# A change to a kernel

A Trainium2 kernel in Tile. Each change is traced through the code before it is run; then its result is given, and at the end why.

## The inputs

From the reference program:

~~~python
D_MODEL = 1024
BATCH = 1
SEQ = 256
DEPTH = 1
CHUNK = 64
MIX_WIDTH = D_MODEL
GLA_HEADS = 4
GLA_DV = (MIX_WIDTH // 2) // GLA_HEADS
GLA_DK = GLA_DV // 2
GLA_GATE_RANK = 16
GLA_GATE_NORM = 16.0
RET_HEADS = 4
RET_DV = (MIX_WIDTH // 2) // RET_HEADS
RET_DK = RET_DV // 2
ROPE_BASE = 10000.0
N_EXPERTS = 32
TOP_K = 4
D_FF = D_MODEL
SWIGLU_ALPHA = 1.702
SWIGLU_LIMIT = 7.0
MOE_BLOCK = 256
LN_EPS = 1e-5
MAX_STREAM_OFFSET = 4096
DEEPNORM_ALPHA = (2.0 * DEPTH) ** 0.25
DEEPNORM_BETA = (8.0 * DEPTH) ** -0.25
PROJ_SIZES = (GLA_HEADS * GLA_DK, GLA_HEADS * GLA_DK, GLA_HEADS * GLA_DV, GLA_HEADS * GLA_DV, GLA_GATE_RANK,
              RET_HEADS * RET_DK, RET_HEADS * RET_DK, RET_HEADS * RET_DV, RET_HEADS * RET_DV)
PROJ_WIDTH = sum(PROJ_SIZES)
VALUE_BLOCKS = (2, 7)
kernel_name = 'hybrid_gla_retention_moe_deepnorm'
_first_inputs = setup_inputs
_narrow_inputs = setup_inputs
~~~

The reference program's inputs, by name, type and shape:

~~~text
x: float32 [1, 256, 1024]
positions: int32 [1, 256]
ln_in_g: float32 [1024]
ln_in_b: float32 [1024]
w_in: float32 [1, 1024, 3088]
gla_gate_w: float32 [1, 16, 256]
gla_gate_b: float32 [1, 256]
gla_norm_g: float32 [1, 128]
ret_norm_g: float32 [1, 512]
ret_norm_b: float32 [1, 512]
w_out: float32 [1, 1024, 1024]
ln1_g: float32 [1, 1024]
ln1_b: float32 [1, 1024]
router_w: float32 [1, 1024, 32]
router_b: float32 [1, 32]
moe_w1: float32 [1, 32, 1024, 2048]
moe_b1: float32 [1, 32, 2048]
moe_w2: float32 [1, 32, 1024, 1024]
moe_b2: float32 [1, 32, 1024]
ln2_g: float32 [1, 1024]
ln2_b: float32 [1, 1024]
~~~

## The kernel

This version passes the check below. Parts that the changes do not touch are left out, as marked.

~~~python
import math
from contextlib import ExitStack
import numpy as np
import concourse.bass as bass
import concourse.tile as tile
from concourse import mybir
from concourse.bass import ds
from concourse.masks import make_identity
from concourse._compat import with_exitstack
F32 = mybir.dt.float32
F32R = mybir.dt.float32r
I32 = mybir.dt.int32
U8 = mybir.dt.uint8
AF = mybir.ActivationFunctionType
ALU = mybir.AluOpType
AX = mybir.AxisListType
P = 128
D = 1024
S = 256
KC = D // P
NT = S // P
CH = 64
NCH = S // CH
E = 32
CAP = 64
EPS = 1e-5
ALPHA = 2.0 ** 0.25
BIG = 3.0e38
SIGM = "sigmoid_and_others"
WARM = 44
NS = 20
WH, WL = 3, 2
EXPLN = "natural_log_exp_and_others"
GIN, BIN, G1, B1, G2, B2, RG, RB, GG, IVF, SGN, NROW = 0, 8, 16, 24, 32, 40, 48, 52, 56, 57, 58, 59
@with_exitstack
def tile_layer(ctx: ExitStack, tc: tile.TileContext, x, positions, rows_d, bc_d, gate_d, w_in, wglr_d,
               w_out, rw_d, router_b, bias_d, moe_w1, moe_w2, out):
    nc = tc.nc
    V, A, G, T = nc.vector, nc.scalar, nc.gpsimd, nc.tensor
    def pool(stack, name, bufs=1, **kw):
        return stack.enter_context(tc.tile_pool(name=name, bufs=bufs, **kw))
    const = pool(ctx, "const")
# ... lines 43 to 45 left out
    hl = pool(late, "hl", side="right")
    def bank(tag, name):
        return psum.tile([P, 512], F32, tag=tag, name=name, bufs=4 if tag == "h" else 2)
    def slot(i, name, dt=F32):
        if i == NS:
            return const.tile([P, 2048], dt, tag="tokA", name=name)
        return slots_pool.tile([P, 2048], dt, tag=f"s{i}", name=name)
    def cut(tl, sizes, kinds):
        res_, at = [], 0
        for n, kd in zip(sizes, kinds):
            v = tl[:, at:at + n]
            at += n
            res_.append(v if kd is None else v.rearrange(kd[0], **kd[1]))
        assert at <= 2048
        return res_
    CT = ("p (c t) -> p c t", dict(c=2))
    def granule(i, src, k, n, name):
        g = slot(i, name).rearrange("p (k n) -> p k n", k=k)
        nc.sync.dma_start(g, src.rearrange("(k p) n -> p k n", p=P))
        return g
    def preload(table, after):
        with tc.issue_after(after.ins):
            A.preload_act_table_set(table)
    xt = const.tile([P, NT, D], F32, name="xt", tag="tokA")
    for t in range(NT):
        nc.sync.dma_start(xt[:, t, :], x[0, t * P:(t + 1) * P, :])
    s19 = slot(19, "misc")
    rotq, rotk, gatew, glrT, scan, upf, rows, w_glr = cut(
        s19, (512, 512, 256, 256, 128, 128, 128, 128),
        (CT, CT, None, None, None, None, None, ("p (k n) -> p k n", dict(k=KC))))
    gatew, glrT = gatew[0:32], glrT[0:32]
    nc.sync.dma_start(rows[:NROW], rows_d)
    nc.sync.dma_start(w_glr, wglr_d.rearrange("p (k n) -> p k n", k=KC))
    wi = w_in[0]
    def w_cols(c0, name, sl):
        return [granule(sl[kh], wi[kh * 512:(kh + 1) * 512, c0:c0 + 512], 4, 512, f"{name}{kh}") for kh in range(2)]
    w_gqk = w_cols(0, "w_gqk", (0, 1))
    s18 = slot(18, "rscore")
    sr, dist, posi = cut(s18, (1536, 256, 256), (("p (b h i) -> p b h i", dict(b=3, h=4)), None, None))
    posi = posi.bitcast(I32)
    nc.sync.dma_start(gatew, gate_d)
    nc.sync.dma_start(posi, positions.to_broadcast([P, S]))
    A.preload_act_table_set(EXPLN)
    ident = const.tile([P, P], F32, name="ident")
    make_identity(nc, ident)
    G.memset(scan, 1.0 / 16.0)
    G.affine_select(out=scan, in_=scan, compare_op=ALU.is_ge, fill=0.0, base=0,
                    pattern=[[1, P]], channel_multiplier=-1)
    G.memset(scan[0:CH, CH:P], 0.0)
    G.memset(upf, 1.0)
    G.affine_select(out=upf, in_=upf, compare_op=ALU.is_gt, fill=0.0, base=0,
                    pattern=[[-1, P]], channel_multiplier=1)
    G.memset(upf[CH:P, 0:CH], 0.0)
    up = const.tile([P, P], U8, name="up")
    G.tensor_copy(up, upf)
    ones = const.tile([P, P], F32, name="ones")
# ... lines 102 to 104 left out
    sg, ang, turns = cut(s17, (1536, 256, 256), (("p (b h i) -> p b h i", dict(b=3, h=4)), None, None))
    G.memset(sg[CH:P, 0:2, :, 0:CH], 0.0)
    seats = const.tile([P, CAP], F32, name="seats")
    G.iota(seats, pattern=[[1, CAP]], base=1, channel_multiplier=0, allow_small_or_imprecise_dtypes=True)
    sel = const.tile([P, E], F32, name="sel")
    G.memset(sel, 0.0)
    for i in range(4):
        G.affine_select(out=sel, in_=sel, compare_op=ALU.not_equal, fill=1.0, base=-32 * i,
                        pattern=[[-1, E]], channel_multiplier=1)
    lx = const.tile([P, NT, E + 4], F32, name="lx")
    G.memset(lx[:, :, E:], BIG)
    warm = bank("y", "warm")
    for _ in range(WARM):
        T.transpose(warm[:, 0:P], ident, ident)
    cols = const.tile([P, NROW], F32, name="cols")
    pc = bank("m", "pc")
    T.transpose(pc[:, :NROW], rows[:NROW], ident[:NROW, :NROW])
    V.tensor_copy(cols, pc[:, :NROW])
    def small(name, n, tag, dt=F32):
        return const.tile([P, n], dt, name=name, tag=f"{tag}{n}", bufs=2)
    def newton(y, w, ve):
        if ve.shape[-1] == 1:
            V.scalar_tensor_tensor(w, y, ve, y, op0=ALU.mult, op1=ALU.mult)
        else:
            V.tensor_mul(w, y, y)
            V.tensor_mul(w, w, ve)
        V.tensor_scalar(w, w, -0.5, 1.5, op0=ALU.mult, op1=ALU.add)
        V.tensor_mul(y, y, w)
    def rstd_act(var, n, name):
        ve, y, w = (small(name + q, n, q) for q in ("_v", "_y", "_w"))
        V.tensor_scalar(ve, var, EPS, None, op0=ALU.add)
        A.activation(y, ve, AF.Ln)
        A.activation(y, y, AF.Exp, scale=-0.5)
        newton(y, w, ve)
        return y
    def rstd_dve(var, n, name):
        ve, y, w = (small(name + q, n, q) for q in ("_v", "_y", "_w"))
        V.tensor_scalar(ve, var, EPS, None, op0=ALU.add)
        V.tensor_scalar(y.bitcast(I32), ve.bitcast(I32), -0.5, 1597463007.0, op0=ALU.mult, op1=ALU.add)
        for _ in range(3):
            newton(y, w, ve)
        return y
    def stats_tiles(name):
        return (const.tile([P, 2, 6], F32, name=name + "_st", tag="lnst", bufs=2),
                const.tile([P, 2], F32, name=name + "_mv", tag="lnmv", bufs=2))
    def split(src, k, n, name, into=None):
        if into is None:
            into = (hl.tile([P, 512], F32R, name=name + "_h", tag="wh", bufs=WH),
                    hl.tile([P, 512], F32R, name=name + "_l", tag="wl", bufs=WL))
        hi, lo = (v.rearrange("p (k n) -> p k n", k=k) for v in into)
        A.activation(hi, src, AF.Copy)
        V.tensor_sub(lo, src, hi.bitcast(F32))
        return hi, lo
    hTh = slot(11, "hTh", F32R).rearrange("p (k t) -> p k t", k=KC)
    hTl = slot(12, "hTl", F32R).rearrange("p (k t) -> p k t", k=KC)
    hT = slot(14, "hT").rearrange("p (k t) -> p k t", k=KC)
    for t in range(NT):
        ts = slice(t * P, (t + 1) * P)
        st, mv = stats_tiles(f"ln0_{t}")
        for i in range(2):
            V.bn_stats(st[:, i, :], xt[:, t, i * 512:(i + 1) * 512])
        V.bn_aggr(mv, st)
        r = rstd_act(mv[:, 1:2], 1, f"ln0_{t}")
        V.tensor_scalar(xt[:, t, :], xt[:, t, :], mv[:, 0:1], r, op0=ALU.subtract, op1=ALU.mult)
        for q in range(2):
            pt = bank("h", f"phT{t}{q}").rearrange("p (k t) -> p k t", k=4)
            for k in range(4):
                c = 4 * q + k
                T.transpose(pt[:, k, :], xt[:, t, c * P:(c + 1) * P], ident)
            for k in range(4):
                c = 4 * q + k
                gs, bs = cols[:, GIN + c:GIN + c + 1], cols[:, BIN + c:BIN + c + 1]
                if q:
                    A.activation(hT[:, c, ts], pt[:, k, :], AF.Identity, bias=bs, scale=gs)
                else:
                    V.tensor_scalar(hT[:, c, ts], pt[:, k, :], gs, bs, op0=ALU.mult, op1=ALU.add)
            cq = slice(4 * q, 4 * q + 4)
            A.activation(hTh[:, cq, ts], hT[:, cq, ts], AF.Copy)
            (V if q else G).tensor_sub(hTl[:, cq, ts], hT[:, cq, ts], hTh[:, cq, ts].bitcast(F32))
    def proj_T(w, name):
        ps = [bank("h", f"p_{name}{j}").rearrange("p (c t) -> p c t", c=2) for j in range(2)]
        for kh in range(2):
            for j in range(2):
                for c in range(2):
                    c0 = j * 256 + c * P
                    hi, lo = split(w[kh][:, :, c0:c0 + P], 4, P, f"{name}{j}{kh}{c}")
                    for k in range(4):
                        for i, (a, b) in enumerate(((hi, hTh), (hi, hTl), (lo, hTh))):
                            T.matmul(ps[j][:, c, :], a[:, k, :], b[:, 4 * kh + k, :],
                                     start=(kh == 0 and c == 0 and k == 0 and i == 0),
                                     stop=(kh == 1 and c == 1 and k == 3 and i == 2), skip_group_check=True)
        return ps
    pq, pk_ = proj_T(w_gqk, "gqk")
    w_rqk = w_cols(1552, "w_rqk", (2, 3))
    s10 = slot(10, "ln_in")
    bg, bb = cut(s10, (D, D), (None, None))
    for v, i in ((bg, 0), (bb, 1)):
        nc.sync.dma_start(v, bc_d[i:i + 1, :].to_broadcast([P, D]))
    w_gv = w_cols(512, "w_gv", (4, 5))
    w_rv = w_cols(2064, "w_rv", (6, 7))
    w_gg = w_cols(1024, "w_gg", (8, 9))
    glr = rows[:, 0:32].rearrange("p (t r) -> p t r", t=NT)
    pglr = [bank("m", f"pglr{t}") for t in range(NT)]
    for t in range(NT):
        for k in range(KC):
            T.matmul(pglr[t][:, 0:16], hT[:, k, t * P:(t + 1) * P], w_glr[:, k, :], start=(k == 0), stop=(k == KC - 1))
        V.tensor_copy(glr[:, t, :], pglr[t][:, 0:16])
    pgT = bank("m", "pgT")
    for t in range(NT):
        T.transpose(pgT[0:16, t * P:(t + 1) * P], glr[:, t, :], ident)
    V.tensor_copy(glrT[0:16, :], pgT[0:16, 0:S])
    s13 = slot(13, "gqk")
    gqT, gkT, dec = cut(s13, (512, 512, 1024), (CT, CT, ("p (h t) -> p h t", dict(h=4))))
    A.activation(gqT, pq, AF.Copy, scale=0.125)
    A.activation(gkT, pk_, AF.Copy)
    res = const.tile([P, NT, D], F32, name="res")
    for t in range(NT):
        G.tensor_mul(res[:, t, :], xt[:, t, :], bg)
        G.tensor_add(res[:, t, :], res[:, t, :], bb)
    pz = bank("m", "pz").rearrange("p (t c) -> p t c", t=NT)
    for t in range(NT):
        T.matmul(pz[:, t, :], glrT[:, t * P:(t + 1) * P], gatew, start=True, stop=True)
    la, lm, raw, swp = cut(hl.tile([P, 2048], F32, name="logs", tag="oTh"), (512,) * 4, (CT,) * 4)
    bT, eb, enb, edb = cut(hl.tile([P, 2048], F32, name="decays", tag="oTl"), (512,) * 4, (CT,) * 4)
    A.activation(la, pz, AF.Abs)
    V.tensor_scalar(lm, pz, 0.0, None, op0=ALU.min)
    A.activation(la, la, AF.Exp, scale=-1.0)
    A.activation(la, la, AF.Ln, bias=1.0)
    V.tensor_sub(la, lm, la)
    pb = bank("m", "pb").rearrange("p (c t) -> p c t", c=2)
    for c in range(2):
        for t in range(NT):
            T.matmul(pb[:, c, t * P:(t + 1) * P], la[:, t, c * P:(c + 1) * P], scan, start=True, stop=True)
    V.tensor_copy(bT, pb)
    A.activation(eb, bT, AF.Exp)
    A.activation(enb, bT, AF.Exp, scale=-1.0)
    b4 = bT.rearrange("p c (n s) -> p (c n) s", s=CH)
    V.tensor_sub(edb.rearrange("p c (n s) -> p (c n) s", s=CH),
                 b4[:, :, CH - 1:CH].to_broadcast([P, 2 * NCH, CH]), b4)
    last_exp = A.activation(edb, edb, AF.Exp)
    qe, qn, ke, kn = cut(slot(14, "gfac"), (512,) * 4, (CT,) * 4)
    kd, ka, kx, qx, sin, cos = cut(slot(15, "gcross"), (512, 512, 256, 256, 256, 256), (CT, CT, CT, CT, None, None))
    V.tensor_mul(qe, gqT, eb)
    G.tensor_mul(qn, gqT, enb)
    V.tensor_mul(kn, gkT, enb)
    G.tensor_mul(ke, gkT, eb)
    V.tensor_mul(kd, gkT, edb)
    ka4, kd4, kn4 = (v.rearrange("p c (n s) -> p (c n) s", s=CH) for v in (ka, kd, kn))
    G.tensor_copy(ka4[:, 0::2, :], kd4[:, 0::2, :])
    G.tensor_copy(ka4[:, 1::2, :], kn4[:, 1::2, :])
    for c in range(2):
        V.tensor_scalar(kx[:, c, 0:CH], kd[:, c, 0:CH], eb[:, c, 2 * CH - 1:2 * CH], None, op0=ALU.mult)
        V.tensor_scalar(qx[:, c, CH:P], qe[:, c, P + CH:S], eb[:, c, 3 * CH - 1:3 * CH], None, op0=ALU.mult)
    G.tensor_copy(kx[:, :, CH:P], kd[:, :, CH:P])
    G.tensor_copy(qx[:, :, 0:CH], qe[:, :, P:P + CH])
    lg = [math.log1p(-2.0 ** (-5.0 - h)) for h in range(4)]
    G.iota(dist, pattern=[[1, S]], base=0, channel_multiplier=-1, allow_small_or_imprecise_dtypes=True)
    A.activation(dist, dist, AF.Abs)
    for h in range(4):
        A.activation(dec[:, h, :], dist, AF.Exp, scale=lg[h])
    G.memset(dec[CH:P, :, 0:CH], 0.0)
    G.tensor_copy(turns, posi)
    V.tensor_scalar(ang, turns, cols[:, IVF:IVF + 1], None, op0=ALU.mult)
    MAGIC = 12582912.0
    V.tensor_scalar(turns, ang, 1.0 / (2.0 * math.pi), MAGIC, op0=ALU.mult, op1=ALU.add)
    V.tensor_scalar(turns, turns, -MAGIC, None, op0=ALU.add)
    c1 = 6.28125
    c2 = float(np.round((2 * math.pi - c1) * 2.0 ** 20) / 2.0 ** 20)
    c3 = 2 * math.pi - c1 - c2
    for c in (c1, c2, c3):
        V.scalar_tensor_tensor(ang, turns, -c, ang, op0=ALU.mult, op1=ALU.add)
    V.tensor_scalar(ang, ang, 3.1415925, -3.1415925, op0=ALU.min, op1=ALU.max)
    with tc.issue_after(last_exp.ins):
        A.activation(sin, ang, AF.Sin, scale=cols[:, SGN:SGN + 1])
        last_sin = A.activation(cos, ang, AF.Sin, scale=0.5)
    V.tensor_mul(cos, cos, cos)
    V.tensor_scalar(cos, cos, -2.0, 1.0, op0=ALU.mult, op1=ALU.add)
    preload(SIGM, last_sin)
    for j, pr in enumerate(proj_T(w_rqk, "rqk")):
        sc_ = 1.0 if j == 0 else 0.125
        A.activation(raw, pr, AF.Copy, scale=sc_)
        for q in range(4):
            A.activation(swp[32 * q:32 * q + 32], pr[32 * (q ^ 1):32 * (q ^ 1) + 32], AF.Copy, scale=sc_)
        rot = rotk if j else rotq
        V.tensor_mul(rot, raw, cos[:, None, :].to_broadcast([P, 2, S]))
        G.tensor_mul(swp, swp, sin[:, None, :].to_broadcast([P, 2, S]))
        V.tensor_add(rot, rot, swp)
    vals = cut(slot(16, "vals"), (1024, 1024), (("p (t n) -> p t n", dict(t=NT)),) * 2)
    def values(w, v, name):
        pv = [bank("h", f"p_{name}{t}") for t in range(NT)]
        for k in range(KC):
            hi, lo = split(w[k // 4][:, k % 4:k % 4 + 1, :], 1, 512, f"{name}{k}")
            for t in range(NT):
                ts = slice(t * P, (t + 1) * P)
                for i, (a, b) in enumerate(((hTh, hi), (hTl, hi), (hTh, lo))):
                    T.matmul(pv[t], a[:, k, ts], b[:, 0, :], start=(k == 0 and i == 0), stop=(k == KC - 1 and i == 2))
        for t in range(NT):
            A.activation(v[:, t, :], pv[t], AF.Copy)
    gv, rv = vals
    values(w_gv, gv, "gv")
    w_rg = w_cols(2576, "w_rg", (0, 1))
    half = [slice(0, CH), slice(CH, P)]
    los = [bank("y", f"lo{par}").rearrange("p (n c i) -> p n c i", n=2, c=2) for par in range(2)]
    his = [bank("m", f"hi{par}").rearrange("p (n c i) -> p n c i", n=2, c=2) for par in range(2)]
# ... lines 309 to 346 left out
    o = const.tile([P, NT, 8, P], F32, name="o", tag="tokA")
# ... lines 348 to 376 left out
    s19 = slot(19, "misc2")
# ... lines 378 to 381 left out
    rbt = const.tile([P, E], F32, name="rbt")
# ... lines 383 to 385 left out
    rws = const.tile([P, 2, E], F32, name="rws")
    V.tensor_reduce(rws[:, 0, :], rwg.rearrange("p k e -> p e k"), axis=AX.X, op=ALU.add)
    V.tensor_reduce(rws[:, 1, :], rwb.rearrange("p k e -> p e k"), axis=AX.X, op=ALU.add)
    cs = const.tile([P, E], F32, name="cs")
    c0 = const.tile([P, E], F32, name="c0")
# ... lines 391 to 396 left out
    G.affine_select(out=upto, in_=upto, compare_op=ALU.is_ge, fill=0.0, base=0,
                    pattern=[[1, P]], channel_multiplier=-1)
    oTh = hl.tile([P, 2048], F32R, name="oTh").rearrange("p (c t) -> p c t", c=8)
    oTl = hl.tile([P, 2048], F32R, name="oTl").rearrange("p (c t) -> p c t", c=8)
# ... lines 401 to 422 left out
    def mix_unit(kk, n, parts, t):
        ts = slice(t * P, (t + 1) * P)
        for i, (a, b) in enumerate(((oTh, 0), (oTl, 0), (oTh, 1))):
            T.matmul(pm[t][n], a[:, kk, ts], parts[b][:, 0, :], start=(kk == 0 and i == 0), stop=(kk == 7 and i == 2))
    held = {}
# ... lines 428 to 442 left out
    mask = const.tile([P, NT, E], F32, name="mask")
    gate = const.tile([P, NT, E], F32, name="gate")
    pos = const.tile([P, NT, E], F32, name="pos")
    top = const.tile([P, NT, 8], F32, name="top")
# ... lines 447 to 467 left out
        V.scalar_tensor_tensor(lt, cs, nmr, c0, op0=ALU.mult, op1=ALU.add)
# ... lines 469 to 480 left out
    late.close()
    mp = pool(ctx, "mp", side="right", reuse_waits="tile")
    bt = mp.tile([P, 2, 512], F32, name="bt")
    nc.sync.dma_start(bt, bias_d.rearrange("p (a n) -> p a n", a=2))
    def finish_routing():
# ... lines 486 to 488 left out
        most = const.tile([1, 1], F32, name="most")
        mosti = const.tile([1, 1], I32, name="mosti")
# ... lines 491 to 501 left out
    def one_hot(pos2, name):
        hot = mp.tile([P, NT, P], F32, name="hot" + name, tag="hot", bufs=2)
        for t in range(NT):
            V.tensor_tensor(hot[:, t, :].rearrange("p (e s) -> p e s", e=2),
                            seats[:, None, :].to_broadcast([P, 2, CAP]),
                            pos2[:, t, :, None].to_broadcast([P, 2, CAP]), op=ALU.is_equal)
        return hot
    def gather(hot, name):
        xg = mp.tile([P, KC, P], F32, name="xg" + name, tag="xg")
# ... lines 511 to 521 left out
        return xg
    def pair_product(ps, lhs, k, ws, first, last=False):
        for i in range(2):
            T.matmul(ps[i * CAP:(i + 1) * CAP, :], lhs[:, k, i * CAP:(i + 1) * CAP], ws[i],
                     start=first, stop=last, skip_group_check=True)
    def add_bias(ps, bsel, nb, at=0):
        r = slice(32 * (nb % 4), 32 * (nb % 4) + 32)
        T.matmul(ps, bsel[r, :], bt[r, nb // 4, at:at + ps.shape[-1]], start=False, stop=False, skip_group_check=True,
                 tile_position=(32 * (nb % 4), 0))
    def hidden(xg, sel2, load, name, mid=None):
        bsel = mp.tile([P, P], F32, name="bsel" + name, tag="bsel")
        G.tensor_copy(bsel.rearrange("p (e s) -> p e s", e=2), sel2[:, :, None].to_broadcast([P, 2, CAP]))
        blocks = (0, 2, 1, 3)
        ps = [bank("h", f"ph{name}{b}") for b in blocks]
        for k in range(KC):
            ws = [load("w1", i, k) for i in range(2)]
            for j, b in enumerate(blocks):
                pair_product(ps[j], xg, k, [w[:, b * 512:(b + 1) * 512] for w in ws], k == 0, k == KC - 1)
                if k == 4:
                    add_bias(ps[j], bsel, b)
        if mid:
            mid()
        aT = mp.tile([P, KC, P], F32, name="aT" + name, tag="aT")
        for hf in range(2):
            pglu, plin = ps[2 * hf:2 * hf + 2]
            glu = mp.tile([P, 512], F32, name=f"glu{name}{hf}", tag="glu", bufs=2)
            V.tensor_scalar(glu, pglu, 7.0, None, op0=ALU.min)
            A.activation(pglu, glu, AF.Sigmoid, scale=1.702)
            V.tensor_mul(glu, glu, pglu)
            V.tensor_scalar(plin, plin, 7.0, -7.0, op0=ALU.min, op1=ALU.max)
            V.scalar_tensor_tensor(glu, plin, 1.0, glu, op0=ALU.add, op1=ALU.mult)
            pa = bank("y", f"pa{name}{hf}").rearrange("p (k s) -> p k s", k=4)
            for k in range(4):
                T.transpose(pa[:, k, :], glu[:, k * P:(k + 1) * P], ident)
            A.activation(aT[:, hf * 4:hf * 4 + 4, :], pa, AF.Copy)
        return aT, bsel
    def outputs(aT, bsel, load, name):
        y = mp.tile([P, D], F32, name="y" + name, tag="y")
        py = [bank("y", f"py{name}{n}") for n in range(2)]
        for g in range(4):
            ws = [load("w2", i, g) for i in range(2)]
            for k in range(2):
                for n in range(2):
                    pair_product(py[n], aT, 2 * g + k, [w.rearrange("p (k n) -> p k n", k=2)[:, k, n * 512:(n + 1) * 512] for w in ws],
                                 g == 0 and k == 0, g == 3 and k == 1)
                    if g == 2 and k == 0:
                        add_bias(py[n], bsel, 4 + n)
        for n in range(2):
            A.activation(y[:, n * 512:(n + 1) * 512], py[n], AF.Copy)
        return y
    def gated(hot, gate2, name):
        hog = mp.tile([P, NT, P], F32, name="hog" + name, tag="hog")
        for t in range(NT):
            h_ = hot[:, t, :].rearrange("p (e s) -> p e s", e=2)
            G.tensor_tensor(hog[:, t, :].rearrange("p (e s) -> p e s", e=2), h_,
                            gate2[:, t, :, None].to_broadcast([P, 2, CAP]), op=ALU.mult)
        pg_ = bank("m", "pg" + name).rearrange("p (t s) -> p t s", t=4)
        for t in range(NT):
            T.transpose(pg_[:, t, :], hog[:, t, :], ident)
        gT = mp.tile([P, NT, P], F32, name="gT" + name, tag="gT")
        A.activation(gT, pg_[:, 0:NT, :], AF.Copy)
        return gT
    def spread(c_, n, tag, name):
        ps = bank(tag, name)
        for k in range(4):
            dg = mp.tile([P, P], F32, name=f"dg{name}{k}", tag="dg", bufs=2)
            G.tensor_scalar(dg, ident, cols[:, c_ + 4 * n + k:c_ + 4 * n + k + 1], None, op0=ALU.mult)
            T.matmul(ps[:, k * P:(k + 1) * P], ones, dg, start=True, stop=True)
        return ps
    st2 = const.tile([P, NT, 4, 6], F32, name="st2")
    mv2 = const.tile([P, NT, 2], F32, name="mv2")
    def scatter(y, gT, at, n, name, stats=False):
        for t in range(NT):
            po = bank("m", f"po{name}{at}{t}")
            T.matmul(po[:, 0:n], gT[:, t, :], y[:, at:at + n], start=True, stop=True)
            V.tensor_add(acc[:, t, at:at + n], acc[:, t, at:at + n], po[:, 0:n])
            if stats:
                for c in range(at, at + n, 256):
                    V.bn_stats(st2[:, t, c // 256, :], acc[:, t, c:c + 256])
    order = [5, 14, 15, 17, 6, 7, 13, 16, 18, 8, 9, NS, 0, 1, 11, 12, 2, 10, 4, 3, 19]
    seq = [0]
    def next_slot():
        i = seq[0]
        seq[0] += 1
        if i < len(order):
            return order[i]
        return [s_ for s_ in order if s_ != NS][(i - len(order)) % NS]
    NP = E // 2
    hots, xgs = {}, {}
    def begin(p):
        hots[p] = one_hot(pos[:, :, 2 * p:2 * p + 2], f"_{p}")
        xgs[p] = gather(hots[p], f"_{p}")
    begin(0)
    mosti = finish_routing()
    acc = None
    gb2 = None
    for p in range(NP):
        nm = f"_{p}"
        gT = gated(hots[p], gate[:, :, 2 * p:2 * p + 2], nm)
        def load(what, i, g):
            w = slot(next_slot(), f"{what}{nm}{i}_{g}")
            if what == "w1":
                nc.sync.dma_start(w, moe_w1[0, 2 * p + i][g * P:(g + 1) * P, :])
            else:
                nc.sync.dma_start(w.rearrange("p (k n) -> p k n", k=2),
                                  moe_w2[0, 2 * p + i][g * 2 * P:(g + 1) * 2 * P, :].rearrange("(k p) n -> p k n", p=P))
            return w
        aT, bsel = hidden(xgs[p], sel[:, 2 * p:2 * p + 2], load, nm, mid=(lambda: begin(p + 1)) if p + 1 < NP else None)
        if p == 0:
            acc = const.tile([P, NT, D], F32, name="acc", tag="tokA")
            for n in range(2):
                ns = slice(n * 512, (n + 1) * 512)
                pg1, pb1 = spread(G1, n, "m", f"g1{n}"), spread(B1, n, "m", f"b1{n}")
                for t in range(NT):
                    V.scalar_tensor_tensor(acc[:, t, ns], res[:, t, ns], ALPHA, pg1, op0=ALU.mult, op1=ALU.mult)
                    V.scalar_tensor_tensor(acc[:, t, ns], pb1, ALPHA, acc[:, t, ns], op0=ALU.mult, op1=ALU.add)
        if p + 1 < NP:
            y = outputs(aT, bsel, load, nm)
            for n in range(2):
                scatter(y, gT, n * 512, 512, nm)
            continue
        y = mp.tile([P, D], F32, name="y" + nm, tag="y")
        py = bank("y", "py_last0")
        for kh in range(2):
            ws = []
            for i in range(2):
                w = slot(next_slot(), f"w2{nm}{i}_0{kh}").rearrange("p (k n) -> p k n", k=4)
                nc.sync.dma_start(w, moe_w2[0, 2 * p + i][kh * 512:(kh + 1) * 512, 0:512].rearrange("(k p) n -> p k n", p=P))
                ws.append(w)
            for k in range(4):
                pair_product(py, aT, 4 * kh + k, [w[:, k, :] for w in ws], kh == 0 and k == 0, kh == 1 and k == 3)
            if kh == 0:
                add_bias(py, bsel, 4)
        A.activation(y[:, 0:512], py, AF.Copy)
        for q in range(2):
            at = 512 + 256 * q
            py = bank("y" if q == 0 else "h", f"py_last{q + 1}")[:, 0:256]
            ws = [slot(next_slot(), f"w2{nm}{i}_1{q}").rearrange("p (k n) -> p k n", k=8) for i in range(2)]
            m = 8 if q == 0 else 2
            for kq in range(0, 8, m):
                for i in range(2):
                    nc.sync.dma_start(ws[i][:, kq:kq + m, :], moe_w2[0, 2 * p + i][kq * P:(kq + m) * P, at:at + 256]
                                      .rearrange("(k p) n -> p k n", p=P))
            for k in range(8):
                pair_product(py, aT, k, [w[:, k, :] for w in ws], k == 0, k == 7)
                if k == 0:
                    add_bias(py, bsel, 5, 256 * q)
            if q == 0:
                scatter(y, gT, 0, 512, nm, stats=True)
                kept = next_slot()
                gb2 = slot(kept, "gb2").rearrange("p (a n) -> p a n", a=2)
                for n in range(2):
                    for a, c_ in enumerate((G2, B2)):
                        A.activation(gb2[:, a, n * 512:(n + 1) * 512], spread(c_, n, "h", f"gb2{a}{n}"), AF.Copy)
            A.activation(y[:, at:at + 256], py, AF.Copy)
            scatter(y, gT, at, 256, nm, stats=True)
    count = nc.values_load(mosti[0:1, 0:1], min_val=0, max_val=S)
    w1r = moe_w1[0].rearrange("e d n -> (e d) n")
    w2r = moe_w2[0].rearrange("e d n -> (e d) n")
    free = [s_ for s_ in order if s_ not in (NS, kept)]
    with tc.If(count > CAP):
        for r in range(1, S // CAP):
            V.tensor_scalar(pos, pos, -float(CAP), None, op0=ALU.add)
            with tc.For_i(0, NP, 1) as p:
                nm = f"_r{r}"
                hot = one_hot(pos[:, :, 0:2], nm)
                xg = gather(hot, nm)
                gT = gated(hot, gate[:, :, 0:2], nm)
                at_ = [0]
                def load(what, i, g):
                    w = slot(free[at_[0] % len(free)], f"{what}{nm}{i}_{g}")
                    at_[0] += 1
                    if what == "w1":
                        nc.sync.dma_start(w, w1r[ds(p * (2 * D) + (i * D + g * P), P), :])
                    else:
                        nc.sync.dma_start(w.rearrange("p (k n) -> p k n", k=2),
                                          w2r[ds(p * (2 * D) + (i * D + g * 2 * P), 2 * P), :].rearrange("(k p) n -> p k n", p=P))
                    return w
# ... lines 700 to 703 left out
                for tl in (pos, gate, sel):
                    tmp = mp.tile([P, NT, E], F32, name="turn", tag="turn")
# ... lines 706 to 709 left out
        for t in range(NT):
            for c in range(4):
                V.bn_stats(st2[:, t, c, :], acc[:, t, c * 256:(c + 1) * 256])
    for t in range(NT):
        V.bn_aggr(mv2[:, t, :], st2[:, t])
    r = rstd_dve(mv2[:, :, 1], 2, "ln2")
    nmr = small("nmr2", 1, "nmr")
    V.scalar_tensor_tensor(nmr, mv2[:, 1, 0:1], -1.0, r[:, 1:2], op0=ALU.mult, op1=ALU.mult)
    for t, n in ((1, 0), (0, 0), (0, 1), (1, 1)):
        ns = slice(n * 512, (n + 1) * 512)
        a, g_, b_ = acc[:, t, ns], gb2[:, 0, ns], gb2[:, 1, ns]
        if (t, n) == (1, 0):
            A.activation(a, a, AF.Identity, bias=nmr, scale=r[:, 1:2])
# ... lines 723 to 728 left out
_OUT = (1, S, D)
def _laid_out(i):
    f = np.float32
    inv_freq = f(1) / (f(10000) ** np.linspace(0, 1, 32, dtype=f))
    rows = np.concatenate([np.asarray(v).reshape(-1) for v in (
        i['ln_in_g'], i['ln_in_b'], i['ln1_g'], i['ln1_b'], i['ln2_g'], i['ln2_b'], i['ret_norm_g'], i['ret_norm_b'], i['gla_norm_g'],
        np.tile(inv_freq, 4), np.tile(np.repeat(f([-1, 1]), 32), 2))]).reshape(NROW, P)
# ... lines 736 to 740 left out
    bias = np.zeros((P, 2, 512), f)
# ... lines 742 to 748 left out
def kernel(**inputs):
# ... lines 750 to 753 left out
    for name, a in _laid_out(inputs).items():
        a = np.ascontiguousarray(a)
        arrays[f"in_{name}_dram"] = a
        args.append(nc.dram_tensor(f"in_{name}_dram", a.shape, mybir.dt.from_np(a.dtype), kind="ExternalInput").ap())
    args.append(nc.dram_tensor("out_0_dram", _OUT, F32, kind="ExternalOutput").ap())
# ... lines 759 to 763 left out
~~~

## The check

Each version is built for the chip and then run in the instruction-level simulator with its race detector on. The run must end, and the outputs must be finite and agree with the reference within bounds. A version can fail by a data race, a semaphore race, a deadlock, NaN or inf, wrong values, a read of memory that it has not written, or a refusal by the build. The simulator fills memory that was never written with NaN and refuses most reads of bytes that still belong to an earlier tile. Tile gives a tile its slot at its first write; tiles of one tag take their slots in the order in which the code first writes them, while other ready work may be reordered; a deadlock over slots is found when the kernel is built. The race detector takes semaphore waits and drains, with what follows from them, as order. Queue order serves between TensorE's matmuls and transposes, except in the row-tile case below; on another engine it does not order a compute instruction's write after an earlier compute instruction's read, whatever the distance. It also counts as data races, when nothing orders them, two engines on one PSUM bank and 32-partition quadrant, reads included; two matmuls from different row tiles of one tiling mode into one bank and quadrant; and two Pool instructions in which different Q7 cores both read or both write the same 16 partitions, the cores being counted from each operand's start partition. A wait on an engine's compute instruction covers its earlier compute instructions. Most reads of SBUF or PSUM bytes last written under another tensor's name are refused, padding included.

## Change 1, to the kernel above

~~~diff
--- before.py
+++ after.py
@@ -27,7 +27,7 @@
 ALPHA = 2.0 ** 0.25
 BIG = 3.0e38
 SIGM = "sigmoid_and_others"
-WARM = 44
+WARM, WARM2 = 44, 16
 NS = 20
 WH, WL = 3, 2
 EXPLN = "natural_log_exp_and_others"
@@ -75,16 +75,16 @@
         (CT, CT, None, None, None, None, None, ("p (k n) -> p k n", dict(k=KC))))
     gatew, glrT = gatew[0:32], glrT[0:32]
     nc.sync.dma_start(rows[:NROW], rows_d)
-    nc.sync.dma_start(w_glr, wglr_d.rearrange("p (k n) -> p k n", k=KC))
+    s18 = slot(18, "rscore")
+    sr, dist, posi = cut(s18, (1536, 256, 256), (("p (b h i) -> p b h i", dict(b=3, h=4)), None, None))
+    posi = posi.bitcast(I32)
+    nc.sync.dma_start(posi, positions.to_broadcast([P, S]))
     wi = w_in[0]
     def w_cols(c0, name, sl):
         return [granule(sl[kh], wi[kh * 512:(kh + 1) * 512, c0:c0 + 512], 4, 512, f"{name}{kh}") for kh in range(2)]
     w_gqk = w_cols(0, "w_gqk", (0, 1))
-    s18 = slot(18, "rscore")
-    sr, dist, posi = cut(s18, (1536, 256, 256), (("p (b h i) -> p b h i", dict(b=3, h=4)), None, None))
-    posi = posi.bitcast(I32)
+    nc.sync.dma_start(w_glr, wglr_d.rearrange("p (k n) -> p k n", k=KC))
     nc.sync.dma_start(gatew, gate_d)
-    nc.sync.dma_start(posi, positions.to_broadcast([P, S]))
     A.preload_act_table_set(EXPLN)
     ident = const.tile([P, P], F32, name="ident")
     make_identity(nc, ident)
@@ -113,13 +113,15 @@
                         pattern=[[-1, E]], channel_multiplier=1)
     lx = const.tile([P, NT, E + 4], F32, name="lx")
     G.memset(lx[:, :, E:], BIG)
-    warm = bank("y", "warm")
-    for _ in range(WARM):
-        T.transpose(warm[:, 0:P], ident, ident)
     cols = const.tile([P, NROW], F32, name="cols")
     pc = bank("m", "pc")
     T.transpose(pc[:, :NROW], rows[:NROW], ident[:NROW, :NROW])
     V.tensor_copy(cols, pc[:, :NROW])
+    warm = bank("y", "warm")
+    def keep_warm(n):
+        for _ in range(n):
+            T.transpose(warm[:, 0:P], ident, ident)
+    keep_warm(WARM)
     def small(name, n, tag, dt=F32):
         return const.tile([P, n], dt, name=name, tag=f"{tag}{n}", bufs=2)
     def newton(y, w, ve):
@@ -158,29 +160,34 @@
     hTh = slot(11, "hTh", F32R).rearrange("p (k t) -> p k t", k=KC)
     hTl = slot(12, "hTl", F32R).rearrange("p (k t) -> p k t", k=KC)
     hT = slot(14, "hT").rearrange("p (k t) -> p k t", k=KC)
-    for t in range(NT):
-        ts = slice(t * P, (t + 1) * P)
+    pts = {}
+    for t in range(NT):
         st, mv = stats_tiles(f"ln0_{t}")
         for i in range(2):
             V.bn_stats(st[:, i, :], xt[:, t, i * 512:(i + 1) * 512])
         V.bn_aggr(mv, st)
         r = rstd_act(mv[:, 1:2], 1, f"ln0_{t}")
         V.tensor_scalar(xt[:, t, :], xt[:, t, :], mv[:, 0:1], r, op0=ALU.subtract, op1=ALU.mult)
+    for t in range(NT):
         for q in range(2):
-            pt = bank("h", f"phT{t}{q}").rearrange("p (k t) -> p k t", k=4)
+            pts[t, q] = bank("h", f"phT{t}{q}").rearrange("p (k t) -> p k t", k=4)
             for k in range(4):
                 c = 4 * q + k
-                T.transpose(pt[:, k, :], xt[:, t, c * P:(c + 1) * P], ident)
-            for k in range(4):
-                c = 4 * q + k
+                last_tr = T.transpose(pts[t, q][:, k, :], xt[:, t, c * P:(c + 1) * P], ident)
+    with tc.issue_after(last_tr.ins):
+        keep_warm(WARM2)
+    for q in range(2):
+        cq = slice(4 * q, 4 * q + 4)
+        for t in range(NT):
+            ts = slice(t * P, (t + 1) * P)
+            for c in range(4 * q, 4 * q + 4):
                 gs, bs = cols[:, GIN + c:GIN + c + 1], cols[:, BIN + c:BIN + c + 1]
                 if q:
-                    A.activation(hT[:, c, ts], pt[:, k, :], AF.Identity, bias=bs, scale=gs)
+                    A.activation(hT[:, c, ts], pts[t, q][:, c % 4, :], AF.Identity, bias=bs, scale=gs)
                 else:
-                    V.tensor_scalar(hT[:, c, ts], pt[:, k, :], gs, bs, op0=ALU.mult, op1=ALU.add)
-            cq = slice(4 * q, 4 * q + 4)
-            A.activation(hTh[:, cq, ts], hT[:, cq, ts], AF.Copy)
-            (V if q else G).tensor_sub(hTl[:, cq, ts], hT[:, cq, ts], hTh[:, cq, ts].bitcast(F32))
+                    V.tensor_scalar(hT[:, c, ts], pts[t, q][:, c % 4, :], gs, bs, op0=ALU.mult, op1=ALU.add)
+            last_h = A.activation(hTh[:, cq, ts], hT[:, cq, ts], AF.Copy)
+            last_l = (V if t else G).tensor_sub(hTl[:, cq, ts], hT[:, cq, ts], hTh[:, cq, ts].bitcast(F32))
     def proj_T(w, name):
         ps = [bank("h", f"p_{name}{j}").rearrange("p (c t) -> p c t", c=2) for j in range(2)]
         for kh in range(2):
@@ -203,6 +210,42 @@
     w_gv = w_cols(512, "w_gv", (4, 5))
     w_rv = w_cols(2064, "w_rv", (6, 7))
     w_gg = w_cols(1024, "w_gg", (8, 9))
+    logs = hl.tile([P, 2048], F32, name="logs", tag="oTh")
+    la, lm, raw, swp = cut(logs, (512,) * 4, (CT,) * 4)
+    kd, ka, kx, qx, sin, cos = cut(slot(15, "gcross"), (512, 512, 256, 256, 256, 256), (CT, CT, CT, CT, None, None))
+    G.tensor_copy(turns, posi)
+    with tc.issue_after(last_l.ins):
+        V.tensor_scalar(ang, turns, cols[:, IVF:IVF + 1], None, op0=ALU.mult)
+    MAGIC = 12582912.0
+    V.tensor_scalar(turns, ang, 1.0 / (2.0 * math.pi), MAGIC, op0=ALU.mult, op1=ALU.add)
+    V.tensor_scalar(turns, turns, -MAGIC, None, op0=ALU.add)
+    c1 = 6.28125
+    c2 = float(np.round((2 * math.pi - c1) * 2.0 ** 20) / 2.0 ** 20)
+    c3 = 2 * math.pi - c1 - c2
+    for c in (c1, c2, c3):
+        V.scalar_tensor_tensor(ang, turns, -c, ang, op0=ALU.mult, op1=ALU.add)
+    V.tensor_scalar(ang, ang, 3.1415925, -3.1415925, op0=ALU.min, op1=ALU.max)
+    with tc.issue_after(last_h.ins):
+        A.activation(sin, ang, AF.Sin, scale=cols[:, SGN:SGN + 1])
+        last_sin = A.activation(cos, ang, AF.Sin, scale=0.5)
+    V.tensor_mul(cos, cos, cos)
+    V.tensor_scalar(cos, cos, -2.0, 1.0, op0=ALU.mult, op1=ALU.add)
+    preload(EXPLN, last_sin)
+    s13 = slot(13, "gqk")
+    gqT, gkT, dec = cut(s13, (512, 512, 1024), (CT, CT, ("p (h t) -> p h t", dict(h=4))))
+    A.activation(gqT, pq, AF.Copy, scale=0.125)
+    A.activation(gkT, pk_, AF.Copy)
+    lg = [math.log1p(-2.0 ** (-5.0 - h)) for h in range(4)]
+    G.iota(dist, pattern=[[1, S]], base=0, channel_multiplier=-1, allow_small_or_imprecise_dtypes=True)
+    with tc.issue_after(last_sin.ins):
+        A.activation(dist, dist, AF.Abs)
+        for h in range(4):
+            A.activation(dec[:, h, :], dist, AF.Exp, scale=lg[h])
+    G.memset(dec[CH:P, :, 0:CH], 0.0)
+    res = const.tile([P, NT, D], F32, name="res")
+    for t in range(NT):
+        G.tensor_mul(res[:, t, :], xt[:, t, :], bg)
+        G.tensor_add(res[:, t, :], res[:, t, :], bb)
     glr = rows[:, 0:32].rearrange("p (t r) -> p t r", t=NT)
     pglr = [bank("m", f"pglr{t}") for t in range(NT)]
     for t in range(NT):
@@ -213,23 +256,24 @@
     for t in range(NT):
         T.transpose(pgT[0:16, t * P:(t + 1) * P], glr[:, t, :], ident)
     V.tensor_copy(glrT[0:16, :], pgT[0:16, 0:S])
-    s13 = slot(13, "gqk")
-    gqT, gkT, dec = cut(s13, (512, 512, 1024), (CT, CT, ("p (h t) -> p h t", dict(h=4))))
-    A.activation(gqT, pq, AF.Copy, scale=0.125)
-    A.activation(gkT, pk_, AF.Copy)
-    res = const.tile([P, NT, D], F32, name="res")
-    for t in range(NT):
-        G.tensor_mul(res[:, t, :], xt[:, t, :], bg)
-        G.tensor_add(res[:, t, :], res[:, t, :], bb)
+    for j, pr in enumerate(proj_T(w_rqk, "rqk")):
+        sc_ = 1.0 if j == 0 else 0.125
+        A.activation(raw, pr, AF.Copy, scale=sc_)
+        for q in range(4):
+            A.activation(swp[32 * q:32 * q + 32], pr[32 * (q ^ 1):32 * (q ^ 1) + 32], AF.Copy, scale=sc_)
+        rot = rotk if j else rotq
+        V.tensor_mul(rot, raw, cos[:, None, :].to_broadcast([P, 2, S]))
+        G.tensor_mul(swp, swp, sin[:, None, :].to_broadcast([P, 2, S]))
+        V.tensor_add(rot, rot, swp)
     pz = bank("m", "pz").rearrange("p (t c) -> p t c", t=NT)
     for t in range(NT):
         T.matmul(pz[:, t, :], glrT[:, t * P:(t + 1) * P], gatew, start=True, stop=True)
-    la, lm, raw, swp = cut(hl.tile([P, 2048], F32, name="logs", tag="oTh"), (512,) * 4, (CT,) * 4)
     bT, eb, enb, edb = cut(hl.tile([P, 2048], F32, name="decays", tag="oTl"), (512,) * 4, (CT,) * 4)
-    A.activation(la, pz, AF.Abs)
     V.tensor_scalar(lm, pz, 0.0, None, op0=ALU.min)
-    A.activation(la, la, AF.Exp, scale=-1.0)
-    A.activation(la, la, AF.Ln, bias=1.0)
+    with tc.issue_after(last_sin.ins):
+        A.activation(la, pz, AF.Abs)
+        A.activation(la, la, AF.Exp, scale=-1.0)
+        A.activation(la, la, AF.Ln, bias=1.0)
     V.tensor_sub(la, lm, la)
     pb = bank("m", "pb").rearrange("p (c t) -> p c t", c=2)
     for c in range(2):
@@ -243,7 +287,6 @@
                  b4[:, :, CH - 1:CH].to_broadcast([P, 2 * NCH, CH]), b4)
     last_exp = A.activation(edb, edb, AF.Exp)
     qe, qn, ke, kn = cut(slot(14, "gfac"), (512,) * 4, (CT,) * 4)
-    kd, ka, kx, qx, sin, cos = cut(slot(15, "gcross"), (512, 512, 256, 256, 256, 256), (CT, CT, CT, CT, None, None))
     V.tensor_mul(qe, gqT, eb)
     G.tensor_mul(qn, gqT, enb)
     V.tensor_mul(kn, gkT, enb)
@@ -257,38 +300,6 @@
         V.tensor_scalar(qx[:, c, CH:P], qe[:, c, P + CH:S], eb[:, c, 3 * CH - 1:3 * CH], None, op0=ALU.mult)
     G.tensor_copy(kx[:, :, CH:P], kd[:, :, CH:P])
     G.tensor_copy(qx[:, :, 0:CH], qe[:, :, P:P + CH])
-    lg = [math.log1p(-2.0 ** (-5.0 - h)) for h in range(4)]
-    G.iota(dist, pattern=[[1, S]], base=0, channel_multiplier=-1, allow_small_or_imprecise_dtypes=True)
-    A.activation(dist, dist, AF.Abs)
-    for h in range(4):
-        A.activation(dec[:, h, :], dist, AF.Exp, scale=lg[h])
-    G.memset(dec[CH:P, :, 0:CH], 0.0)
-    G.tensor_copy(turns, posi)
-    V.tensor_scalar(ang, turns, cols[:, IVF:IVF + 1], None, op0=ALU.mult)
-    MAGIC = 12582912.0
-    V.tensor_scalar(turns, ang, 1.0 / (2.0 * math.pi), MAGIC, op0=ALU.mult, op1=ALU.add)
-    V.tensor_scalar(turns, turns, -MAGIC, None, op0=ALU.add)
-    c1 = 6.28125
-    c2 = float(np.round((2 * math.pi - c1) * 2.0 ** 20) / 2.0 ** 20)
-    c3 = 2 * math.pi - c1 - c2
-    for c in (c1, c2, c3):
-        V.scalar_tensor_tensor(ang, turns, -c, ang, op0=ALU.mult, op1=ALU.add)
-    V.tensor_scalar(ang, ang, 3.1415925, -3.1415925, op0=ALU.min, op1=ALU.max)
-    with tc.issue_after(last_exp.ins):
-        A.activation(sin, ang, AF.Sin, scale=cols[:, SGN:SGN + 1])
-        last_sin = A.activation(cos, ang, AF.Sin, scale=0.5)
-    V.tensor_mul(cos, cos, cos)
-    V.tensor_scalar(cos, cos, -2.0, 1.0, op0=ALU.mult, op1=ALU.add)
-    preload(SIGM, last_sin)
-    for j, pr in enumerate(proj_T(w_rqk, "rqk")):
-        sc_ = 1.0 if j == 0 else 0.125
-        A.activation(raw, pr, AF.Copy, scale=sc_)
-        for q in range(4):
-            A.activation(swp[32 * q:32 * q + 32], pr[32 * (q ^ 1):32 * (q ^ 1) + 32], AF.Copy, scale=sc_)
-        rot = rotk if j else rotq
-        V.tensor_mul(rot, raw, cos[:, None, :].to_broadcast([P, 2, S]))
-        G.tensor_mul(swp, swp, sin[:, None, :].to_broadcast([P, 2, S]))
-        V.tensor_add(rot, rot, swp)
     vals = cut(slot(16, "vals"), (1024, 1024), (("p (t n) -> p t n", dict(t=NT)),) * 2)
     def values(w, v, name):
         pv = [bank("h", f"p_{name}{t}") for t in range(NT)]
@@ -299,9 +310,12 @@
                 for i, (a, b) in enumerate(((hTh, hi), (hTl, hi), (hTh, lo))):
                     T.matmul(pv[t], a[:, k, ts], b[:, 0, :], start=(k == 0 and i == 0), stop=(k == KC - 1 and i == 2))
         for t in range(NT):
-            A.activation(v[:, t, :], pv[t], AF.Copy)
+            done = A.activation(v[:, t, :], pv[t], AF.Copy)
+        return done
     gv, rv = vals
-    values(w_gv, gv, "gv")
+    gv_done = values(w_gv, gv, "gv")
+    with tc.issue_after(last_exp.ins):
+        preload(SIGM, gv_done)
     w_rg = w_cols(2576, "w_rg", (0, 1))
     half = [slice(0, CH), slice(CH, P)]
     los = [bank("y", f"lo{par}").rearrange("p (n c i) -> p n c i", n=2, c=2) for par in range(2)]
@@ -528,9 +542,12 @@
         r = slice(32 * (nb % 4), 32 * (nb % 4) + 32)
         T.matmul(ps, bsel[r, :], bt[r, nb // 4, at:at + ps.shape[-1]], start=False, stop=False, skip_group_check=True,
                  tile_position=(32 * (nb % 4), 0))
-    def hidden(xg, sel2, load, name, mid=None):
+    def selector(sel2, name):
         bsel = mp.tile([P, P], F32, name="bsel" + name, tag="bsel")
         G.tensor_copy(bsel.rearrange("p (e s) -> p e s", e=2), sel2[:, :, None].to_broadcast([P, 2, CAP]))
+        return bsel
+    def hidden(xg, sel2, load, name, mid=None):
+        bsel = selector(sel2, name)
         blocks = (0, 2, 1, 3)
         ps = [bank("h", f"ph{name}{b}") for b in blocks]
         for k in range(KC):
@@ -543,18 +560,21 @@
             mid()
         aT = mp.tile([P, KC, P], F32, name="aT" + name, tag="aT")
         for hf in range(2):
-            pglu, plin = ps[2 * hf:2 * hf + 2]
+            activate(aT, hf, ps[2 * hf:2 * hf + 2], name)
+        return aT, bsel
+    def activate(aT, hf, ps, name):
+        if True:
+            pglu, plin = ps
             glu = mp.tile([P, 512], F32, name=f"glu{name}{hf}", tag="glu", bufs=2)
             V.tensor_scalar(glu, pglu, 7.0, None, op0=ALU.min)
-            A.activation(pglu, glu, AF.Sigmoid, scale=1.702)
+            sig = A.activation(pglu, glu, AF.Sigmoid, scale=1.702)
             V.tensor_mul(glu, glu, pglu)
             V.tensor_scalar(plin, plin, 7.0, -7.0, op0=ALU.min, op1=ALU.max)
             V.scalar_tensor_tensor(glu, plin, 1.0, glu, op0=ALU.add, op1=ALU.mult)
             pa = bank("y", f"pa{name}{hf}").rearrange("p (k s) -> p k s", k=4)
             for k in range(4):
                 T.transpose(pa[:, k, :], glu[:, k * P:(k + 1) * P], ident)
-            A.activation(aT[:, hf * 4:hf * 4 + 4, :], pa, AF.Copy)
-        return aT, bsel
+            return A.activation(aT[:, hf * 4:hf * 4 + 4, :], pa, AF.Copy), sig
     def outputs(aT, bsel, load, name):
         y = mp.tile([P, D], F32, name="y" + name, tag="y")
         py = [bank("y", f"py{name}{n}") for n in range(2)]
@@ -626,7 +646,8 @@
                 nc.sync.dma_start(w.rearrange("p (k n) -> p k n", k=2),
                                   moe_w2[0, 2 * p + i][g * 2 * P:(g + 1) * 2 * P, :].rearrange("(k p) n -> p k n", p=P))
             return w
-        aT, bsel = hidden(xgs[p], sel[:, 2 * p:2 * p + 2], load, nm, mid=(lambda: begin(p + 1)) if p + 1 < NP else None)
+        if p + 1 < NP:
+            aT, bsel = hidden(xgs[p], sel[:, 2 * p:2 * p + 2], load, nm, mid=lambda: begin(p + 1))
         if p == 0:
             acc = const.tile([P, NT, D], F32, name="acc", tag="tokA")
             for n in range(2):
@@ -640,18 +661,32 @@
             for n in range(2):
                 scatter(y, gT, n * 512, 512, nm)
             continue
+        kept = next_slot()
+        gb2 = slot(kept, "gb2").rearrange("p (a n) -> p a n", a=2)
+        for n in range(2):
+            for a, c_ in enumerate((G2, B2)):
+                A.activation(gb2[:, a, n * 512:(n + 1) * 512], spread(c_, n, "y", f"gb2{a}{n}"), AF.Copy)
+        def block(ps, lhs, w, c_, nb, nm):
+            for kh in range(2):
+                ws = []
+                for i in range(2):
+                    wt = slot(next_slot(), f"{nm}{i}{kh}").rearrange("p (k n) -> p k n", k=4)
+                    nc.sync.dma_start(wt, w[0, 2 * p + i][kh * 512:(kh + 1) * 512, c_:c_ + 512].rearrange("(k p) n -> p k n", p=P))
+                    ws.append(wt)
+                for k in range(4):
+                    pair_product(ps, lhs, 4 * kh + k, [w_[:, k, :] for w_ in ws], kh == 0 and k == 0, kh == 1 and k == 3)
+                if kh == 0:
+                    add_bias(ps, bsel, nb)
+        bsel = selector(sel[:, 2 * p:2 * p + 2], nm)
+        aT = mp.tile([P, KC, P], F32, name="aT" + nm, tag="aT")
+        for hf in range(2):
+            ps = [bank("h", f"ph{nm}{hf}{j}") for j in range(2)]
+            for j in range(2):
+                block(ps[j], xgs[p], moe_w1, j * D + hf * 512, 2 * j + hf, f"w1{nm}{hf}{j}")
+            activate(aT, hf, ps, nm)
         y = mp.tile([P, D], F32, name="y" + nm, tag="y")
         py = bank("y", "py_last0")
-        for kh in range(2):
-            ws = []
-            for i in range(2):
-                w = slot(next_slot(), f"w2{nm}{i}_0{kh}").rearrange("p (k n) -> p k n", k=4)
-                nc.sync.dma_start(w, moe_w2[0, 2 * p + i][kh * 512:(kh + 1) * 512, 0:512].rearrange("(k p) n -> p k n", p=P))
-                ws.append(w)
-            for k in range(4):
-                pair_product(py, aT, 4 * kh + k, [w[:, k, :] for w in ws], kh == 0 and k == 0, kh == 1 and k == 3)
-            if kh == 0:
-                add_bias(py, bsel, 4)
+        block(py, aT, moe_w2, 0, 4, f"w2{nm}")
         A.activation(y[:, 0:512], py, AF.Copy)
         for q in range(2):
             at = 512 + 256 * q
@@ -668,11 +703,6 @@
                     add_bias(py, bsel, 5, 256 * q)
             if q == 0:
                 scatter(y, gT, 0, 512, nm, stats=True)
-                kept = next_slot()
-                gb2 = slot(kept, "gb2").rearrange("p (a n) -> p a n", a=2)
-                for n in range(2):
-                    for a, c_ in enumerate((G2, B2)):
-                        A.activation(gb2[:, a, n * 512:(n + 1) * 512], spread(c_, n, "h", f"gb2{a}{n}"), AF.Copy)
             A.activation(y[:, at:at + 256], py, AF.Copy)
             scatter(y, gT, at, 256, nm, stats=True)
     count = nc.values_load(mosti[0:1, 0:1], min_val=0, max_val=S)
@@ -710,9 +740,15 @@
         for t in range(NT):
             for c in range(4):
                 V.bn_stats(st2[:, t, c, :], acc[:, t, c * 256:(c + 1) * 256])
+    A.preload_act_table_set(EXPLN)
     for t in range(NT):
         V.bn_aggr(mv2[:, t, :], st2[:, t])
-    r = rstd_dve(mv2[:, :, 1], 2, "ln2")
+    ve, r = small("ln2_v", 2, "_v"), small("ln2_y", 2, "_y")
+    V.tensor_scalar(ve, mv2[:, :, 1], EPS, None, op0=ALU.add)
+    A.activation(r, ve, AF.Ln)
+    A.activation(r, r, AF.Exp, scale=-0.5)
+    for t in (1, 0):
+        newton(r[:, t:t + 1], small(f"ln2_w{t}", 1, "_w"), ve[:, t:t + 1])
     nmr = small("nmr2", 1, "nmr")
     V.scalar_tensor_tensor(nmr, mv2[:, 1, 0:1], -1.0, r[:, 1:2], op0=ALU.mult, op1=ALU.mult)
     for t, n in ((1, 0), (0, 0), (0, 1), (1, 1)):
~~~

### Trace

1. The hunks, in order.
 - WARM2 is added. The DMA order changes: `posi` (slot 18) moves ahead of the `w_gqk` granules, and `w_glr` after them.
 - `cols` (bank m) is now made before the warm transposes, which become `keep_warm` on a y bank.
 - The input norm is split into a statistics loop, four live `pts` banks (tag h), and a q-outer/t-inner evacuation that sets `last_h` and `last_l`.
 - The angles, sin/cos, `dec` and `res` move up, and so does `proj_T(w_rqk)`. `logs` and slots 13 and 15 are created earlier, and the table preloads change.
 - `values` returns its last copy. `selector` and `activate` are cut out of `hidden`.
 - The last pair no longer calls `hidden`. It takes `kept`/`gb2` first, spreads through tag y, and runs `block` for w1 and for the first w2 half. The old `gb2` lines go.
 - The tail replaces `rstd_dve` with Ln, Exp and one Newton step per column.

2. DMA moves. Slots 18, 19, 0 and 1 have no earlier tenant at these lines. `posi` is written before `G.tensor_copy(turns, posi)`, and `w_glr` before the `pglr` matmuls. Only the order of independent loads changes.

3. Warm bank. Tag y has 2 buffers. `warm` now lives until the 16 extra transposes, and its next tag-mates are `lo0` and `lo1`. Does the longer life block anything? `issue_after(last_tr.ins)` names a TensorE instruction that is earlier in the code, and no y tile is needed before it. No cycle forms.

4. Input norm. `pts` holds phT00, phT01, phT10 and phT11, which is exactly 4 h banks. `proj_T(w_gqk)` needs two, which are freed once the evacuations have read theirs; those evacuations depend only on `cols` and the transposes. With q=0 VectorE alone reads a bank, with q=1 ScalarE alone, so no two engines read one bank × quadrant. The t=0 and t=1 statistics tiles fit their two buffers each. All of `hTh`, `hTl` and `hT` is written: q in {0,1}, c 0–3 then 4–7, both t.

5. Anchors. `last_l` comes from `(V if t else G)` with t=1, so it is a VectorE instruction, and the `ang` multiply that follows is VectorE. `last_h` and `last_sin` are ScalarE, as are the instructions queued behind them. Each anchor precedes its followers and none depends on a follower. `preload(SIGM, gv_done)` sits under `last_exp`, both ScalarE and both earlier.

6. Moved reads. `cos` and `sin` are written in "gcross" before the rqk products read them. `raw` and `swp` share the "logs" tile with `la` and `lm` but have separate columns. `dec` is written by Exp before its memset. Slot 14 "gfac" still follows the `hT` reads in `pglr`. The h order is phT ×4, gqk ×2, rqk ×2, gv ×2, as it was. Each of these reads has its writer earlier, under the same name.

7. Last-pair indices. Is the new column order right? `block(ps[j], xgs[p], moe_w1, j * D + hf * 512, 2 * j + hf, ...)` gives (hf,j) = (0,0): column 0, bias 0; (0,1): 1024, bias 2; (1,0): 512, bias 1; (1,1): 1536, bias 3. These are the old blocks (0, 2, 1, 3), glu then linear. In each bank the start matmuls fall at kh=0, k=0, for both 64-partition halves, and `add_bias` comes after kh=0. There is one bias row tile per bank, so two row tiles of one tiling mode never share one. The indexing is sound.

8. Bank tags in the last pair. In y order: the p=14 `py` pair, four spreads, two `pa`, `py_last0`, `py_last1`. Each is freed by a ScalarE copy that, weight slots apart, waits on nothing later. Tag h: four `ph`, then `py_last2`. No cycle over banks.

9. Weight slots. `kept` moved, so which slot is it, and is it reused? Pairs 0 to 14 each call `load` 8×2 times for w1 and 4×2 for w2, which is 24; 15 × 24 = 360. `seq[0]` is therefore 360 at `kept = next_slot()`. `order` has 21 entries; without NS it has 20: 5, 14, 15, 17, 6, 7, 13, 16, 18, 8, 9, 0, 1, 11, 12, 2, 10, 4, 3, 19. (360 − 21) % 20 = 339 % 20 = 19, so `kept` is slot 19.

10. What follows it? The four w1 blocks each take 2×2 slots: calls 361 to 376. Call 361 gives 340 % 20 = 0, slot 5; call 370 gives 349 % 20 = 9, slot 8; call 376 gives 355 % 20 = 15, slot 2. The w2 block takes 377 to 380: positions 16, 17, 18, 19, thus slots 10, 4, 3, 19. Call 380 (kh=1, i=1) asks for slot 19, the slot of `gb2`. The old position, for comparison: 16 + 4 + 2 calls came first, so `kept` was call 382, position 1, slot 14, and only calls 383 and 384 followed, slots 15 and 17. There it never came round again.

11. Can slot 19 be shared? `slot` makes a tile with tag `s{i}` in `slots_pool`, whose creation is among lines left out. Twenty tags of 2048 fp32 are 20 × 8 KiB = 160 KiB per partition, and the Trainium skill's SBUF page leaves about 208 KiB usable, so a second buffer per tag, 320 KiB, cannot exist. One tag means one buffer here. `gb2` is first written by the spread copies ahead of the w2 tile in code order, so it owns the slot first.

12. When is `gb2` released? The tail takes `g_, b_ = gb2[:, 0, ns], gb2[:, 1, ns]` for the final norm; the instructions using them are in lines 723 to 728, left out. That use comes after the statistics of `acc`, hence after `scatter(y, gT, 0, 512, ...)`. That scatter reads `y[:, 0:512]`, copied from `py_last0`, whose last four products need the weight tile of call 380. So that tile's DMA waits for `gb2` to be freed, and `gb2`'s last read waits, through `py`, `y`, `acc` and `mv2`, on that DMA. The cycle has no way out, and it depends on no timing.

13. Remaining places. `free` excludes `kept`, so the overflow loop does not touch slot 19. In the tail, `small("ln2_w{t}", 1, "_w")` gives width 1 and the `scalar_tensor_tensor` branch computes y·ve·y, correct for one column; `r` is written by Ln and Exp before Newton reads it. No further fault appears there.

14. Weighing. Steps 2 to 8 and 13 leave nothing open. Steps 9 to 12 give a certain wait cycle over slot 19 between `gb2` and the second weight tile of the last w2 block's second half. It should surface when the build allocates slots, before any value is computed, so a deadlock is forecast.

Verdict before the run: it deadlocks (chance of passing: 4 in 100).

### Result

The version deadlocked.

~~~text
DeadlockException: Deadlock detected!
Tile w2_1511_5504 (needed by I-5505, InstDMACopy from kernel.py::674) is waiting for a slot of tag 's19' of pool 'slots' (bufs=1); all of that tag's slots are held by gb2_5299.
If the tiles on a line above must be live at the same time, raise bufs= for their tag or give some of them another tag.
  line 795, in kernel: with tile.TileContext(nc) as tc:
~~~

## Trying a fix

Steps 9 to 12 found this fault. `w2_1511_5504` is pair 15's tile with `i` = 1, `kh` = 1, call 380; its copy I-5505 waits for `s19` (`bufs=1`), held by `gb2_5299`. A repair must make `next_slot` pass over `kept`, at its new place.

~~~diff
--- before.py
+++ after.py
@@ -621,4 +621,5 @@
     order = [5, 14, 15, 17, 6, 7, 13, 16, 18, 8, 9, NS, 0, 1, 11, 12, 2, 10, 4, 3, 19]
     seq = [0]
+    kept = None
     def next_slot():
         i = seq[0]
@@ -626,5 +627,6 @@
         if i < len(order):
             return order[i]
-        return [s_ for s_ in order if s_ != NS][(i - len(order)) % NS]
+        s_ = [s_ for s_ in order if s_ != NS][(i - len(order)) % NS]
+        return next_slot() if s_ == kept else s_
     NP = E // 2
     hots, xgs = {}, {}
~~~

While `kept` is None nothing changes, and it becomes 19. The last w2 block then takes 10, 4, 3 and, past 19, slot 5; the quarter tiles take 14, 15, 17 and 6. Their former tenants are w1 tiles whose products need no later tile, so no cycle remains, and no space is added. The remaining risk is a race or wrong value elsewhere in this large change, hidden because the build stopped first. Chance of passing: 86 in 100.

The patched version passed the check.

The pass confirms that the wait over slot 19 was the only fault the check found; the patched version was not run on a chip. The patch cures it, and gives up one slot of the rotation while `gb2` lives. Passing over `kept` is one repair, not the only one, as "must" in the try has it: a claim after the last w2 block's slots, or a place for `gb2` outside the rotation, would also keep that block from asking for its slot. `free` already leaves out `kept`. The forecast's "Their former tenants are w1 tiles" fails for slots 10, 4 and 3: those held pair 14's w2 tiles, indices 357 to 359, whose products need no later tile either.

## Why change 1 failed

A tag with one buffer gives its slot to the tile written first, and holds it until that tile's last use. The single buffer comes from the message; the slot's being claimed at the first write, from the check's description. Before the change `kept` was index 382, slot 14, and only indices 383 and 384 followed, on slots 15 and 17, so the rotation never came back to `gb2`.

On a chip. The build stops while the instructions are being ordered, so no program exists and nothing reaches a chip.

The trace in hindsight. Steps 9 to 12 decided it, and their count holds. Step 11 inferred one buffer per tag from space, since the pool's creation is left out; the message settles it. Step 12 leaned on left-out lines for the instructions that read `gb2`, but the printed line that slices it for the final norm supports the reading. The patched version's pass bears out step 13 as well: no further fault showed.

To carry over. When a long-lived tile is taken from a rotating list of single-buffer slots and the claim moves earlier, count the later calls until the rotation returns to that slot. Check whether the tile's last read depends on the tile that would replace it.
